# A change to a kernel

A Trainium2 kernel in Tile. Each change is traced through the code before it is run; then its result is given, and at the end why.

## The inputs

From the reference program:

~~~python
D_MODEL = 1024
BATCH = 1
SEQ = 512
DEPTH = 2
D_MIX = D_MODEL
CHUNK = 128
A_GROUPS = 4
A_WIDTH = D_MIX // 4
A_HEAD = A_WIDTH // A_GROUPS
B_GROUPS = 4
B_WIDTH = D_MIX // 4
CONV_W = 3
C_HEADS = 4
C_WIDTH = D_MIX // 2
C_HEAD = C_WIDTH // C_HEADS
ROPE_BASE = 10000.0
D_PROJ = 2 * A_WIDTH + 3 * B_WIDTH + 4 * C_WIDTH
D_FF = 2816
MACARON = 0.5
EPS = 1e-6
kernel_name = "hybrid_gmlp_shortconv_retention_macaron"
_drawn_inputs = setup_inputs
def setup_inputs(seed: int = 0) -> dict:
    key = jax.random.key(seed)
    ks = jax.random.split(key, 18)
    f32 = jnp.float32
    def w(k, shape, fan_in):
        return jax.random.normal(k, shape, f32) * (fan_in ** -0.5)
    def gain(k, shape):
        return 1.0 + 0.1 * jax.random.normal(k, shape, f32)
    return {
        "x": jax.random.normal(ks[0], (BATCH, SEQ, D_MODEL), f32),
        "ffn1_norm": gain(ks[1], (DEPTH, D_MODEL)),
        "ffn1_w_gate": w(ks[2], (DEPTH, D_MODEL, D_FF), D_MODEL),
        "ffn1_w_up": w(ks[3], (DEPTH, D_MODEL, D_FF), D_MODEL),
        "ffn1_w_down": w(ks[4], (DEPTH, D_FF, D_MODEL), D_FF),
        "mix_norm": gain(ks[5], (DEPTH, D_MODEL)),
        "w_in": w(ks[6], (DEPTH, D_MODEL, D_PROJ), D_MODEL),
        "gmlp_v_norm": gain(ks[7], (DEPTH, A_WIDTH)),
        "gmlp_w_s": w(ks[8], (DEPTH, A_GROUPS, CHUNK, CHUNK), CHUNK),
        "gmlp_b_s": 1.0 + 0.1 * jax.random.normal(ks[9], (DEPTH, A_GROUPS, CHUNK), f32),
        "conv_w": w(ks[10], (DEPTH, CONV_W, B_WIDTH), CONV_W),
        "ret_gn": gain(ks[11], (DEPTH, C_WIDTH)),
        "w_out": w(ks[12], (DEPTH, D_MIX, D_MODEL), D_MIX),
        "ffn2_norm": gain(ks[13], (DEPTH, D_MODEL)),
        "ffn2_w_gate": w(ks[14], (DEPTH, D_MODEL, D_FF), D_MODEL),
        "ffn2_w_up": w(ks[15], (DEPTH, D_MODEL, D_FF), D_MODEL),
        "ffn2_w_down": w(ks[16], (DEPTH, D_FF, D_MODEL), D_FF),
        "final_norm": gain(ks[17], (D_MODEL,)),
    }
def setup_inputs(seed=0):
    import zlib
    import numpy as np
    out = dict(_drawn_inputs(seed))
    spreads = {}
    factors = {}
    for name, (base, spread) in spreads.items():
        noise = np.random.default_rng([zlib.crc32(name.encode()), seed]).standard_normal(out[name].shape)
        drawn = base * np.exp(spread * noise) if base else spread * noise
        out[name] = __import__('jax').numpy.asarray(drawn.astype(out[name].dtype))
    for name, factor in factors.items():
        out[name] = (out[name] * factor).astype(out[name].dtype)
    return out
~~~

## The kernel

This version passes the check below.

~~~python
import math
from contextlib import ExitStack
import concourse.bass as bass
import concourse.tile as tile
from concourse import bass_utils, mybir
from concourse.masks import make_identity
from concourse._compat import with_exitstack
F32 = mybir.dt.float32
F32R = mybir.dt.float32r
AF = mybir.ActivationFunctionType
ALU = mybir.AluOpType
AX = mybir.AxisListType
P = 128
D = 1024
T = 512
DEPTH = 2
FF = 2816
KT = D // P
FT = FF // P
NCH = T // P
HEADS = 4
AG = 4
AH = 64
EPS = 1e-6
KP = KT // 2
FP = FT // 2
H = T // 2
CHUNKS = ((0, 2), (2, 4), (4, 6), (6, 8), (8, 11))
A11, A12, A22, S1, S2, S3, Z4 = range(7)
G1, GM, G2 = 0, 8, 16
GV, GN, CW = 24, 26, 30
PER = 36
NPAR = DEPTH * PER
C_COS, C_SIN, C_DEC, C_XI, C_ZETA = 0, 512, 1024, 1536, 2048
NCON = 2052
@with_exitstack
def trunk(ctx, tc, xt, w_gu1, w_dn1, w_in, w_out, w_gu2, w_dn2, w_last, par, con, wst, bst, gain, out):
    nc = tc.nc
    cpool = ctx.enter_context(tc.tile_pool(name="cpool", bufs=1))
    xpool = ctx.enter_context(tc.tile_pool(name="xpool", bufs=1))
    wpool = ctx.enter_context(tc.tile_pool(name="wpool", bufs=1))
    spool = ctx.enter_context(tc.tile_pool(name="spool", bufs=2))
    pp = ctx.enter_context(tc.tile_pool(name="pp", bufs=8, space=bass.MemoryType.PSUM))
    stage = {}
    def bank(name):
        return pp.tile([P, T], F32, tag="ps", name=name)
    def big(name, dt=F32):
        return stage["pool"].tile([P, 2 * T], dt, tag="h", name=name, bufs=11)
    uid = [0]
    def uniq(s):
        uid[0] += 1
        return f"{s}{uid[0]}"
    xp = [xpool.tile([P, 2 * T], F32, tag=f"x{m}", name=f"x{m}") for m in range(KP)]
    x = [xp[k // 2][:, (k % 2) * T : (k % 2 + 1) * T] for k in range(KT)]
    pcol = cpool.tile([P, NPAR], F32, name="pcol")
    nc.scalar.dma_start(pcol, par)
    pneg = cpool.tile([P, NPAR], F32, name="pneg")
    nc.vector.tensor_scalar(pneg, pcol, -1.0, None, ALU.mult)
    ones = cpool.tile([P, P], F32, name="ones")
    nc.vector.memset(ones, 1.0)
    mhalf = cpool.tile([P, 16], F32, name="mhalf")
    nc.vector.memset(mhalf, -0.5)
    table = cpool.tile([P, 1], F32, name="table")
    nc.scalar.copy(table, mhalf[:, 0:1])
    ident = cpool.tile([P, P], F32, name="ident")
    make_identity(nc, ident)
    def parts(hi, lo, src):
        nc.scalar.copy(hi, src)
        nc.vector.tensor_tensor(lo, src, hi.bitcast(F32), ALU.subtract)
    def load(src):
        n = src.shape[-1]
        raw = wpool.tile([P, 1024], F32, tag="pt", name=uniq("raw"), bufs=3)
        w = wpool.tile([P, 2048], F32R, tag="w2", name=uniq("w"), bufs=3)
        nc.sync.dma_start(raw[:, :n], src)
        parts(w[:, :n], w[:, 1024 : 1024 + n], raw[:, :n])
        return w[:, :1024], w[:, 1024:]
    C = KP * P
    def fetch(src):
        raw = wpool.tile([P, 5 * C], F32, tag="rawq", name=uniq("rawq"), bufs=2)
        s3 = src.rearrange("p (n c) -> p n c", n=4)
        two = raw[:, : 4 * C].rearrange("p (n s c) -> p n s c", n=2, s=2)
        nc.sync.dma_start(two[:, :, 1, :], s3[:, 3:4, :].broadcast_to([P, 2, C]))
        nc.gpsimd.dma_start(
            two[:, :, 1, :], src.rearrange("p (n s c) -> p n s c", n=2, s=2)[:, :, 0, :], accum_op=ALU.add
        )
        nc.sync.dma_start(two[:, :, 0, :], s3[:, :2, :])
        nc.sync.dma_start(raw[:, 4 * C :], s3[:, 2, :])
        return raw
    def forms(raw):
        s = [raw[:, i * C : (i + 1) * C] for i in range(5)]
        d = wpool.tile([P, 6 * C], F32R, tag="w3", name=uniq("wd"), bufs=2)
        hi, lo = d[:, : 3 * C], d[:, 3 * C :]
        two = lambda t: t.rearrange("p (n c) -> p n c", n=2)
        parts(two(hi[:, : 2 * C]), two(lo[:, : 2 * C]), two(raw[:, : 4 * C])[:, :, :C])
        parts(hi[:, 2 * C :], lo[:, 2 * C :], s[4])
        nc.vector.tensor_tensor(s[4], s[1], s[4], ALU.add)
        a = wpool.tile([P, 2048], F32R, tag="w2", name=uniq("wa"), bufs=3)
        parts(a[:, : 2 * C], a[:, 2 * C :], raw[:, 3 * C :])
        nc.vector.tensor_tensor(s[2], s[4], s[2], ALU.add)
        b = wpool.tile([P, 2048], F32R, tag="w2", name=uniq("wb"), bufs=3)
        parts(b[:, : 2 * C], b[:, 2 * C :], raw[:, C : 3 * C])
        part = lambda t, n, i: (t[:, i * C : (i + 1) * C], t[:, (n + i) * C : (n + i + 1) * C])
        return {1: part(d, 3, 0), 2: part(d, 3, 1), 3: part(d, 3, 2), 7: part(a, 2, 0), 6: part(a, 2, 1),
                5: part(b, 2, 0), 4: part(b, 2, 1)}
    def load_plain(src):
        raw = wpool.tile([P, 5 * C], F32, tag="rawq", name=uniq("rawp"), bufs=2)
        nc.sync.dma_start(raw[:, : 4 * C], src)
        d = wpool.tile([P, 6 * C], F32R, tag="w3", name=uniq("wd"), bufs=2)
        e = wpool.tile([P, 2048], F32R, tag="w2", name=uniq("we"), bufs=3)
        parts(d[:, : 3 * C], d[:, 3 * C :], raw[:, : 3 * C])
        parts(e[:, :C], e[:, C : 2 * C], raw[:, 3 * C : 4 * C])
        part = lambda t, n, i: (t[:, i * C : (i + 1) * C], t[:, (n + i) * C : (n + i + 1) * C])
        return part(d, 3, 0), part(d, 3, 1), part(d, 3, 2), part(e, 1, 0)
    def mm3(ps, ah, al, bh, bl, first, last, **kw):
        nc.tensor.matmul(ps, lhsT=ah, rhs=bh, start=first, stop=False, **kw)
        nc.tensor.matmul(ps, lhsT=ah, rhs=bl, start=False, stop=False, **kw)
        nc.tensor.matmul(ps, lhsT=al, rhs=bh, start=False, stop=last, **kw)
    split = parts
    state = {}
    warm_ps = bank("warm")
    xf = [None] * KP
    def form(m, i):
        return xf[m][:, i * H : (i + 1) * H], xf[m][:, (7 + i) * H : (8 + i) * H]
    def xh(k):
        return xf[k // 2][:, (k % 2) * T : (k % 2 + 1) * T]
    def xl(k):
        return xf[k // 2][:, 2 * T + (k % 2) * T : 2 * T + (k % 2 + 1) * T]
    def scratch(i, name):
        if stage["tags"] is None:
            return big(uniq(name))
        return stage["pool"].tile([P, 2 * T], F32, tag=stage["tags"][i], name=uniq(name), bufs=2)
    def gained(m, k, gcol, hi, lo, c):
        g = pcol[:, gcol + 2 * m + k : gcol + 2 * m + k + 1]
        src = x[2 * m + k][:, c]
        nc.scalar.activation(hi, src, AF.Copy, scale=g)
        nc.vector.scalar_tensor_tensor(lo, src, g, hi.bitcast(F32), ALU.mult, ALU.subtract)
    def norm_pair(m, gcol, sums):
        f = xpool.tile([P, 14 * H], F32R, tag=f"xf{m}", name=uniq("xf"))
        xf[m] = f
        if not sums:
            for k in range(2):
                gained(m, k, gcol, xh(2 * m + k), xl(2 * m + k), slice(0, T))
            return
        gained(m, 0, gcol, f[:, :H], f[:, 7 * H : 8 * H], slice(0, H))
        gained(m, 1, gcol, f[:, H : 3 * H], f[:, 8 * H : 10 * H], slice(0, T))
    def norm_sums(m, gcol):
        f, k = xf[m], 2 * m
        w = scratch(1, "xw")
        v = scratch(0, "xv")[:, :T]
        g = gcol + k
        nc.scalar.activation(v, x[k + 1], AF.Copy, scale=pcol[:, g + 1 : g + 2])
        a12, a22 = v[:, :H], v[:, H:]
        s1, s2, s3, z4 = [w[:, i * H : (i + 1) * H] for i in range(4)]
        nc.vector.scalar_tensor_tensor(s1, x[k][:, H:], pcol[:, g : g + 1], a22, ALU.mult, ALU.subtract)
        nc.vector.scalar_tensor_tensor(s2, x[k][:, :H], pneg[:, g : g + 1], s1, ALU.mult, ALU.add)
        nc.vector.scalar_tensor_tensor(s3, s2, -1.0, a22, ALU.mult, ALU.subtract)
        nc.vector.tensor_tensor(z4, s2, a12, ALU.add)
        parts(f[:, 3 * H : 7 * H], f[:, 10 * H :], w)
    def squares(m):
        sq = scratch(1, "sq")
        nc.scalar.activation(sq, xp[m], AF.Square)
        if m == 0:
            state["acc"] = spool.tile([P, T], F32, tag="acc", name=uniq("acc"), bufs=1)
            nc.vector.tensor_tensor(state["acc"], sq[:, :T], sq[:, T:], ALU.add)
        else:
            for i in range(2):
                nc.vector.tensor_tensor(state["acc"], state["acc"], sq[:, i * T : (i + 1) * T], ALU.add)
    def norm_columns():
        acc = state["acc"]
        ps = bank(uniq("pss"))
        for n in range(NCH):
            nc.tensor.matmul(ps[:, n : n + 1], lhsT=acc[:, n * P : (n + 1) * P], rhs=ones[:, 0:1], start=True, stop=True)
        ms = spool.tile([P, NCH], F32, tag="ms", name=uniq("ms"))
        nc.vector.tensor_scalar(ms, ps[:, :NCH], 1.0 / D, EPS, ALU.mult, ALU.add)
        rc = spool.tile([P, NCH], F32, tag="rc", name=uniq("rc"))
        nc.gpsimd.tensor_tensor(rc, ms, mhalf[:, :NCH], ALU.pow)
        state["rc"] = rc
    def norm_rows():
        rc = state["rc"]
        pr = bank(uniq("psr"))
        dg = scratch(1, "dg")
        for n in range(NCH):
            d = dg[:, n * P : (n + 1) * P]
            nc.vector.tensor_scalar(d, ident, rc[:, n : n + 1], None, ALU.mult)
            nc.tensor.matmul(pr[:, n * P : (n + 1) * P], lhsT=ones, rhs=d, start=True, stop=True)
        rr = spool.tile([P, T], F32, tag="rr", name=uniq("rr"), bufs=1)
        nc.scalar.copy(rr, pr)
        state["rr"] = rr
    MOVING = {1: A11, 2: A12, 3: Z4, 4: A22, 5: S1, 6: S2, 7: S3}
    WHEN = {1: 0, 2: 1, 6: 3, 5: 4, 7: 6, 3: 9, 4: 12}
    def product(ps, n, w, first, pairs=range(KP)):
        hi, lo = w[n]
        for m in pairs:
            bh, bl = form(m, MOVING[n])
            c = slice(m * P, (m + 1) * P)
            one = first and m == pairs[0]
            nc.tensor.matmul(ps, lhsT=hi[:, c], rhs=bh, start=one, stop=False, skip_group_check=True)
            nc.tensor.matmul(ps, lhsT=hi[:, c], rhs=bl, start=False, stop=False, skip_group_check=True)
            nc.tensor.matmul(ps, lhsT=lo[:, c], rhs=bh, start=False, stop=m == pairs[-1], skip_group_check=True)
    def block_down(p, l, w_dn, d, f0, hs, first, last):
        n = len(hs)
        raw = wpool.tile([P, 1024], F32, tag="pt", name=uniq("rawd"), bufs=3)
        w = wpool.tile([P, 12 * P], F32R, tag="wdn", name=uniq("wdn"), bufs=2)
        nc.sync.dma_start(raw[:, : n * P], w_dn[l, d, :, f0 * P : (f0 + n) * P])
        parts(w[:, : n * P], w[:, 6 * P : (6 + n) * P], raw[:, : n * P])
        for f in range(n):
            hi, lo = w[:, f * P : (f + 1) * P], w[:, (6 + f) * P : (7 + f) * P]
            mm3(p, hi, lo, hs[f][0], hs[f][1], first and f == 0, last and f == n - 1)
    def add_down(d, p):
        nc.vector.scalar_tensor_tensor(x[d], p, 0.5, x[d], ALU.mult, ALU.add)
    def gate_up(w_gu, first, others, tail, from_start=False):
        quads = [(p, j) for p in range(FP) for j in range(2)]
        steps = [(7 * q + t, 0, q, n) for q in range(len(quads)) for n, t in WHEN.items()]
        steps += [(t, 1, None, work) for t, work in others]
        steps.sort(key=lambda e: e[:2])
        live, gates, raws = {}, {}, {}
        def ahead(q):
            if q < len(quads) and q not in raws:
                raws[q] = fetch(w_gu[quads[q][0], quads[q][1]])
        def begin(q):
            p, j = quads[q]
            ahead(q)
            c = stage["pool"].tile([P, 2 * T], F32, tag="gu"[j], name=uniq("gu"[j]), bufs=2)
            live[q] = {"w": forms(raws[q]), "c": c}
            ahead(q + 1)
        def quarter(q, i):
            return live[q]["c"][:, i * H : (i + 1) * H]
        def psum(q, name):
            if name not in live[q]:
                live[q][name] = bank(uniq(name))[:, :H]
            return live[q][name]
        def matmuls(q, n, pairs=range(KP)):
            name = {1: "pa", 2: "pb", 3: "pc", 4: "pa", 5: "pc", 6: "pa", 7: "pa"}[n]
            fresh_bank = name not in live[q]
            product(psum(q, name), n, live[q]["w"], fresh_bank, pairs)
        def after(q, n):
            c11, c21, c12, c22 = [quarter(q, i) for i in range(4)]
            b = live[q]
            if n == 1:
                nc.scalar.copy(c11, b["pa"])
            elif n == 2:
                nc.vector.tensor_tensor(c11, b["pb"], c11, ALU.add)
            elif n == 6:
                nc.scalar.copy(c12, b["pa"])
            elif n == 5:
                nc.scalar.copy(c22, b["pc"])
            elif n == 7:
                nc.vector.tensor_tensor(c22, c22, b["pa"], ALU.subtract)
            elif n == 3:
                nc.vector.tensor_tensor(c12, b["pc"], c12, ALU.subtract)
            else:
                nc.scalar.copy(c21, b["pa"])
                done(q)
        def done(q):
            p, j = quads[q]
            c = live.pop(q)["c"]
            if j == 0:
                c3 = c.rearrange("p (f t) -> p f t", f=2)
                rr = state["rr"].unsqueeze(1).broadcast_to([P, 2, T])
                nc.vector.tensor_tensor(c3, c3, rr, ALU.mult)
                nc.scalar.activation(c, c, AF.Silu)
                nc.vector.tensor_tensor(c3, c3, rr, ALU.mult)
                gates[p] = c
            else:
                nc.vector.tensor_tensor(c, c, gates.pop(p), ALU.mult)
                h = stage["pool"].tile([P, 4 * T], F32R, tag="hp", name=uniq("h"), bufs=4)
                parts(h[:, : 2 * T], h[:, 2 * T :], c)
                for i in range(2):
                    first.append((h[:, i * T : (i + 1) * T], h[:, (2 + i) * T : (3 + i) * T]))
        if from_start:
            norms = start(w_gu, live, done)
            skip = lambda q, n: q < 2
        else:
            begin(0)
            begin(1)
            for m in range(KP):
                for q in (0, 1):
                    for n in (1, 2):
                        ps = psum(q, ("pa", "pb")[n - 1])
                        hi, lo = live[q]["w"][n]
                        bh, bl = form(m, MOVING[n])
                        c = slice(m * P, (m + 1) * P)
                        mm3(ps, hi[:, c], lo[:, c], bh, bl, m == 0, m == KP - 1, skip_group_check=True)
            for q in (0, 1):
                for n in (1, 2):
                    after(q, n)
            norms = [norm_columns, norm_rows]
            skip = lambda q, n: q < 2 and n < 3
        for _, kind, q, n in steps:
            if kind:
                n()
                continue
            if skip(q, n):
                continue
            if q not in live:
                begin(q)
            matmuls(q, n)
            if norms:
                norms.pop(0)()
            after(q, n)
        tail()
    def start(w_gu, live, done):
        for k in range(12):
            warm = warm_ps[:, (k % 4) * P : (k % 4 + 1) * P]
            nc.tensor.matmul(warm, lhsT=ones, rhs=ones, start=True, stop=True)
        pool = stage["pool"]
        extra = pool.tile([P, 4 * T], F32R, tag="hp", name="a21", bufs=4)
        a21 = [(extra[:, m * H : (m + 1) * H], extra[:, (4 + m) * H : (5 + m) * H]) for m in range(KP)]
        weights = {}
        for m in range(KP):
            nc.sync.dma_start(xp[m], xt[:, 2 * m : 2 * m + 2, :])
            norm_pair(m, G1, True)
            gained(m, 0, G1, a21[m][0], a21[m][1], slice(H, T))
            if m == 0:
                weights[0] = load_plain(w_gu[0, 0])
        weights[1] = load_plain(w_gu[0, 1])
        for j in range(2):
            b11, b21, b22, b12 = weights[j]
            ps = [bank(uniq("pg")) for _ in range(2)]
            for m in range(KP):
                c = slice(m * P, (m + 1) * P)
                kw = {"skip_group_check": True}
                for i, w in ((0, b21), (1, b22)):
                    hi, lo = xf[m][:, H : 3 * H], xf[m][:, 8 * H : 10 * H]
                    mm3(ps[i], w[0][:, c], w[1][:, c], hi, lo, m == 0, False, **kw)
                for i, w in ((0, b11), (1, b12)):
                    for t, a in ((slice(0, H), form(m, A11)), (slice(H, T), a21[m])):
                        mm3(ps[i][:, t], w[0][:, c], w[1][:, c], a[0], a[1], False, m == KP - 1, **kw)
            c = pool.tile([P, 2 * T], F32, tag="gu"[j], name=uniq("gu"[j]), bufs=2)
            for i in range(2):
                nc.scalar.copy(c[:, i * T : (i + 1) * T], ps[i])
            live[j] = {"c": c}
            for m in (2 * j, 2 * j + 1):
                norm_sums(m, G1)
        for m in range(KP):
            squares(m)
        def rows():
            norm_rows()
            done(0)
            done(1)
        return [lambda: None, norm_columns, rows]
    def schedule(l, w_dn, hs):
        def run(d, p0, p1):
            p = bank(uniq("pdn"))
            block_down(p, l, w_dn, d, 2 * p0, hs[2 * p0 : 2 * p1], True, True)
            add_down(d, p)
        return [
            (14 * p1 + 10 + 3.5 * d, lambda d=d, p0=p0, p1=p1: run(d, p0, p1))
            for p0, p1 in CHUNKS[:-1] for d in range(KT)
        ]
    def ffn(l, w_gu, w_dn, after):
        with tc.tile_pool(name=uniq("ffn"), bufs=1, reuse_waits="tile") as pool:
            stage["pool"], stage["tags"] = pool, "gu"
            hs, opened = [], {}
            p0, p1 = CHUNKS[-1]
            f0, f1, f2 = 2 * p0, 2 * p1 - 2, 2 * p1
            def open_block(d):
                opened[d] = bank(uniq("pdn"))
                block_down(opened[d], l, w_dn, d, f0, hs[f0:f1], True, False)
            others = schedule(l, w_dn, hs)
            others += [(14 * p1 + t, lambda d=d: open_block(d)) for d, t in enumerate((0, 3, 6, 7))]
            def tail():
                for d in range(KT):
                    if d in opened:
                        block_down(opened[d], l, w_dn, d, f1, hs[f1:f2], False, True)
                    else:
                        opened[d] = bank(uniq("pdn"))
                        block_down(opened[d], l, w_dn, d, f0, hs[f0:f2], True, True)
                    add_down(d, opened[d])
                    after(d)
            gate_up(w_gu[l], hs, others, tail, l == 0 and w_gu is w_gu1)
    def last_ffn(l, w_gu, w_dn):
        pool = ctx.enter_context(tc.tile_pool(name="last", bufs=1, reuse_waits="tile"))
        stage["pool"], stage["tags"] = pool, "gu"
        xtok, hs, ps = {}, [], {}
        p0, p1 = CHUNKS[-1]
        f0, nf = 2 * p0, 2 * (p1 - p0)
        deps = spool.tile([P, 1], F32, tag="deps", name=uniq("deps"))
        nc.vector.memset(deps, D * EPS)
        def turn(s):
            pt = [bank(uniq("pxt")) for _ in range(NCH)]
            for n in range(NCH):
                for j in range(4):
                    nc.tensor.transpose(pt[n][:, j * P : (j + 1) * P], x[4 * s + j][:, n * P : (n + 1) * P], ident)
            tok = [xpool.tile([P, 2 * T], F32, tag=f"x{2 * s + j}", name=uniq("xtok")) for j in range(2)]
            for n in range(NCH):
                xtok[n, s] = tok[n // 2][:, (n % 2) * T : (n % 2 + 1) * T]
                nc.scalar.copy(xtok[n, s], pt[n])
        def part(w, f, n, s):
            hi, lo = w
            t, c = slice(n * P, (n + 1) * P), slice(s * T, (s + 1) * T)
            if (n, s) not in ps:
                ps[n, s] = bank(uniq("pdn"))
            h = hs[f0 + f]
            mm3(ps[n, s], h[0][:, t], h[1][:, t], hi[:, c], lo[:, c], f == 0, f == nf - 1)
        def whole(f):
            w = load(w_last[f0 + f])
            for n in range(NCH):
                for s in range(2):
                    part(w, f, n, s)
        def tail():
            for s in range(2):
                turn(s)
            for f in range(nf - 3):
                whole(f)
            ws = [load(w_last[f0 + f]) for f in range(nf - 3, nf)]
            gt = pool.tile([P, 2 * T], F32, tag="g", name="gn", bufs=2)
            gn = [gt[:, s * T : (s + 1) * T] for s in range(2)]
            nc.sync.dma_start(gt, gain.broadcast_to([P, D]))
            nc.vector.tensor_scalar(gt, gt, D**0.5, None, ALU.mult)
            for n in range(NCH):
                ss = spool.tile([P, 2], F32, tag="ss", name=uniq("ss"))
                ot = pool.tile([P, 2 * T], F32, tag="u", name=uniq("o"), bufs=2)
                sq = pool.tile([P, 2 * T], F32, tag="g", name=uniq("sq"), bufs=2)
                o = [ot[:, s * T : (s + 1) * T] for s in range(2)]
                for s in range(2):
                    for f in range(nf - 3, nf):
                        part(ws[f - nf + 3], f, n, s)
                    y = xtok[n, s]
                    nc.vector.scalar_tensor_tensor(y, ps[n, s], 0.5, y, ALU.mult, ALU.add)
                    nc.scalar.activation(sq[:, s * T : (s + 1) * T], y, AF.Square, accum_out=ss[:, s : s + 1])
                    nc.vector.tensor_tensor(o[s], y, gn[s], ALU.mult)
                r = spool.tile([P, 1], F32, tag="r", name=uniq("r"))
                nc.vector.scalar_tensor_tensor(r, ss[:, 0:1], ss[:, 1:2], deps, ALU.add, ALU.add)
                rf = spool.tile([P, 1], F32, tag="rf", name=uniq("rf"))
                nc.gpsimd.tensor_tensor(rf, r, mhalf[:, 0:1], ALU.pow)
                nc.scalar.activation(o[0], o[0], AF.Copy, scale=rf)
                nc.vector.tensor_scalar(o[1], o[1], rf, None, ALU.mult)
                for s in range(2):
                    nc.sync.dma_start(out[n * P : (n + 1) * P, s * T : (s + 1) * T], o[s])
        gate_up(w_gu[l], hs, schedule(l, w_dn, hs), tail)
    def mixer(l, after):
        with tc.tile_pool(name=uniq("mix"), bufs=1, reuse_waits="tile") as pool:
            stage["pool"], stage["tags"] = pool, None
            mixing(l, after)
    def mixing(l, after):
        base = l * PER
        ct = wpool.tile([P, 6 * C], F32, tag="w3", name=uniq("ct"), bufs=2)
        nc.sync.dma_start(ct[:, :NCON], con)
        side = wpool.tile([P, 6 * C], F32, tag="w3", name=uniq("side"), bufs=2)
        rt, av = side[:, : 2 * T], side[:, 2 * T : 4 * T]
        wsm = wpool.tile([P, 12 * P], F32, tag="wdn", name=uniq("ws"), bufs=2)
        ws = wsm[:, : AG * P].rearrange("p (g t) -> p g t", g=AG)
        nc.sync.dma_start(ws, wst[l])
        bs = [wsm[:, AG * P + j * P : AG * P + (j + 1) * P] for j in range(2)]
        for g in range(AG):
            nc.sync.dma_start(
                bs[g // 2][(g % 2) * AH : (g % 2 + 1) * AH, :], bst[l, g : g + 1, :].broadcast_to([AH, P])
            )
        for g in range(AG):
            nc.gpsimd.affine_select(
                out=ws[:, g, :], in_=ws[:, g, :], compare_op=ALU.is_ge, fill=0.0, base=0,
                pattern=[[1, P]], channel_multiplier=-1,
            )
        def temp(name):
            return stage["pool"].tile([P, T], F32, tag="y", name=uniq(name), bufs=2)
        def project(block, name):
            hi, lo = load(w_in[l, block])
            p = bank(uniq(name))
            for k in range(KT):
                c = slice(k * P, (k + 1) * P)
                mm3(p, hi[:, c], lo[:, c], xh(k), xl(k), k == 0, k == KT - 1)
            return p
        def project_tokens(block, name):
            ps = [bank(uniq(name)) for _ in range(NCH)]
            for j in range(4):
                hi, lo = load(w_in[l, block + j])
                for n in range(NCH):
                    t = slice(n * P, (n + 1) * P)
                    for k in (2 * j, 2 * j + 1):
                        c = slice((k % 2) * T, (k % 2 + 1) * T)
                        mm3(ps[n], xh(k)[:, t], xl(k)[:, t], hi[:, c], lo[:, c], k == 0, k == KT - 1)
            return ps
        qk = [big(uniq("q")) for _ in range(2)] + [big(uniq("k")) for _ in range(2)]
        head = lambda w, h: qk[2 * w + h // 2][:, (h % 2) * T : (h % 2 + 1) * T]
        ahead = [project(0, "pqk")]
        norm_columns()
        ahead.append(project(1, "pqk"))
        norm_rows()
        rc, rr = state["rc"], state["rr"]
        for w in range(2):
            for h in range(HEADS):
                p = ahead.pop(0) if ahead else project(4 * w + h, "pqk")
                if w == 0 and h == 0:
                    nc.vector.tensor_tensor(rt[:, :T], ct[:, C_COS : C_COS + T], rr, ALU.mult)
                    nc.vector.tensor_tensor(rt[:, T : 2 * T], ct[:, C_SIN : C_SIN + T], rr, ALU.mult)
                o = head(w, h)
                s = temp("rs")
                nc.vector.tensor_tensor(o, p, rt[:, :T], ALU.mult)
                nc.vector.tensor_tensor(s[:64, :], p[64:, :], rt[64:, T : 2 * T], ALU.mult)
                nc.vector.tensor_tensor(s[64:, :], p[:64, :], rt[:64, T : 2 * T], ALU.mult)
                nc.vector.tensor_tensor(o, o, s, ALU.add)
        vt = [big(uniq("vt")) for _ in range(2)]
        tok = lambda tiles, n: tiles[n // 2][:, (n % 2) * T : (n % 2 + 1) * T]
        for n, p in enumerate(project_tokens(8, "pv")):
            nc.scalar.activation(tok(vt, n), p, AF.Copy, scale=rc[:, n : n + 1])
        sc = [big(uniq("sc")) for _ in range(2)]
        for n in range(NCH):
            p = bank(uniq("psc"))
            t = slice(n * P, (n + 1) * P)
            for h in range(HEADS):
                nc.tensor.matmul(p[:, h * P : (h + 1) * P], lhsT=head(1, h)[:, t], rhs=head(0, h)[:, t], start=True, stop=True)
            nc.vector.tensor_tensor(tok(sc, n), p, ct[:, C_DEC : C_DEC + T], ALU.mult)
        qx = qk[:2]
        for h in range(HEADS):
            nc.vector.tensor_tensor(
                qx[h // 2][:, (h % 2) * T + P : (h % 2 + 1) * T].rearrange("p (n t) -> p n t", n=NCH - 1),
                head(0, h)[:, P:].rearrange("p (n t) -> p n t", n=NCH - 1),
                ct[:, C_XI + h * P : C_XI + (h + 1) * P].unsqueeze(1).broadcast_to([P, NCH - 1, P]),
                ALU.mult,
            )
        kz = [big(uniq("kz")) for _ in range(2)]
        for n in range(NCH - 1):
            p = bank(uniq("pkt"))
            for h in range(HEADS):
                nc.tensor.transpose(p[:, h * P : (h + 1) * P], head(1, h)[:, n * P : (n + 1) * P], ident)
            nc.vector.tensor_tensor(
                tok(kz, n).rearrange("p (h d) -> p h d", h=HEADS),
                p.rearrange("p (h d) -> p h d", h=HEADS),
                ct[:, C_ZETA : C_ZETA + HEADS].unsqueeze(2).broadcast_to([P, HEADS, P]),
                ALU.mult,
            )
        ys = [None] * KT
        hi, lo = load(w_in[l, 16])
        hi2, lo2 = load(w_in[l, 17])
        for n in range(NCH):
            p = bank(uniq("pav"))
            t = slice(n * P, (n + 1) * P)
            for k in range(KT):
                wh, wl = (hi, lo) if k < 4 else (hi2, lo2)
                c = slice((k % 4) * 256, (k % 4 + 1) * 256)
                mm3(p[:, :256], xh(k)[:, t], xl(k)[:, t], wh[:, c], wl[:, c], k == 0, k == KT - 1)
            nc.scalar.activation(av[:, n * 256 : (n + 1) * 256], p[:, :256], AF.Gelu_apprx_tanh, scale=rc[:, n : n + 1])
        st = [big(uniq("st")) for _ in range(2)]
        for n in range(NCH - 1):
            p = bank(uniq("pkv"))
            for h in range(HEADS):
                c = slice(h * P, (h + 1) * P)
                nc.tensor.matmul(p[:, c], lhsT=tok(kz, n)[:, c], rhs=tok(vt, n)[:, c], start=True, stop=True)
            if n == 0:
                nc.scalar.copy(tok(st, 0), p)
            else:
                for h in range(HEADS):
                    c = slice(h * P, (h + 1) * P)
                    gamma = math.exp(P * math.log1p(-(2.0 ** (-5 - h))))
                    nc.vector.scalar_tensor_tensor(tok(st, n)[:, c], tok(st, n - 1)[:, c], gamma, p[:, c], ALU.mult, ALU.add)
        layernorm(av, av, NCH * AG, AH)
        sg = [big(uniq("sg")) for _ in range(2)]
        for n, p in enumerate(project_tokens(12, "pg")):
            nc.scalar.activation(tok(sg, n), p, AF.Silu, scale=rc[:, n : n + 1])
        for n in range(NCH):
            p = bank(uniq("pret"))
            t = slice(n * P, (n + 1) * P)
            for h in range(HEADS):
                c = slice(h * P, (h + 1) * P)
                nc.tensor.matmul(p[:, c], lhsT=tok(sc, n)[:, c], rhs=tok(vt, n)[:, c], start=True, stop=n == 0)
                if n:
                    nc.tensor.matmul(
                        p[:, c], lhsT=qx[h // 2][:, (h % 2) * T + n * P : (h % 2) * T + (n + 1) * P],
                        rhs=tok(st, n - 1)[:, c], start=False, stop=True,
                    )
            yn = temp("yn")
            layernorm(yn, p, HEADS, P)
            nc.vector.tensor_tensor(tok(sg, n), yn, tok(sg, n), ALU.mult)
        def conv(j):
            z = big(uniq("z"))
            p = project(18 + j, "pcg")
            nc.vector.tensor_tensor(z[:, :T], p, rr, ALU.mult)
            p = project(20 + j, "pxin")
            nc.vector.tensor_tensor(z[:, :T], p, z[:, :T], ALU.mult)
            nc.vector.tensor_tensor(z[:, :T], z[:, :T], rr, ALU.mult)
            w = lambda i: pcol[:, base + CW + 2 * i + j : base + CW + 2 * i + j + 1]
            o = z[:, T:]
            nc.vector.tensor_scalar(o, z[:, :T], w(2), None, ALU.mult)
            nc.vector.scalar_tensor_tensor(o[:, 1:], z[:, : T - 1], w(1), o[:, 1:], ALU.mult, ALU.add)
            nc.vector.scalar_tensor_tensor(o[:, 2:], z[:, : T - 2], w(0), o[:, 2:], ALU.mult, ALU.add)
            nc.vector.tensor_tensor(o, o, rr, ALU.mult)
            p = project(22 + j, "pbg")
            nc.vector.tensor_tensor(o, p, o, ALU.mult)
            y = big(uniq("yb"), F32R)
            split(y[:, :T], y[:, T:], o)
            ys[2 + j] = y
        conv(0)
        psv = [bank(uniq("psv")) for _ in range(2)]
        for g in range(AG):
            for n in range(NCH):
                nc.tensor.matmul(
                    psv[g // 2][(g % 2) * AH : (g % 2 + 1) * AH, n * P : (n + 1) * P],
                    lhsT=av[:, n * 256 + g * AH : n * 256 + (g + 1) * AH], rhs=ws[:, g, :], start=True, stop=True,
                )
        sv = big(uniq("sv"))
        for j in range(2):
            nc.vector.scalar_tensor_tensor(
                sv[:, j * T : (j + 1) * T].rearrange("p (n t) -> p n t", n=NCH),
                psv[j].rearrange("p (n t) -> p n t", n=NCH),
                pcol[:, base + GV + j : base + GV + j + 1],
                bs[j].unsqueeze(1).broadcast_to([P, NCH, P]),
                ALU.mult, ALU.add,
            )
        conv(1)
        for h in range(HEADS):
            p = bank(uniq("pyt"))
            for n in range(NCH):
                nc.tensor.transpose(p[:, n * P : (n + 1) * P], tok(sg, n)[:, h * P : (h + 1) * P], ident)
            y = big(uniq("yc"), F32R)
            g = pcol[:, base + GN + h : base + GN + h + 1]
            nc.scalar.activation(y[:, :T], p, AF.Copy, scale=g)
            nc.vector.scalar_tensor_tensor(y[:, T:], p, g, y.bitcast(F32)[:, :T], ALU.mult, ALU.subtract)
            ys[4 + h] = y
        for j in range(2):
            p = project(24 + j, "pu")
            u = temp("u")
            nc.vector.tensor_tensor(u, p, rr, ALU.mult)
            nc.scalar.activation(u, u, AF.Gelu_apprx_tanh)
            b = temp("ya")
            nc.vector.tensor_tensor(b, u, sv[:, j * T : (j + 1) * T], ALU.mult)
            y = big(uniq("yu"), F32R)
            split(y[:, :T], y[:, T:], b)
            ys[j] = y
        order = [4, 5, 6, 7, 2, 3, 0, 1]
        for d in range(KT):
            hi, lo = load(w_out[l, d])
            p = bank(uniq("pout"))
            for i, k in enumerate(order):
                c = slice(k * P, (k + 1) * P)
                mm3(p, hi[:, c], lo[:, c], ys[k][:, :T], ys[k][:, T:], i == 0, i == KT - 1)
            nc.vector.tensor_tensor(x[d], x[d], p, ALU.add)
            after(d)
    def layernorm(dst, src, groups, width):
        s3 = src.rearrange("p (g d) -> p g d", g=groups)
        d3 = dst.rearrange("p (g d) -> p g d", g=groups)
        n = groups * width
        mean = spool.tile([P, groups], F32, tag="mean", name=uniq("mean"))
        nc.vector.tensor_reduce(mean, s3, AX.X, ALU.add)
        nc.vector.tensor_scalar(mean, mean, 1.0 / width, None, ALU.mult)
        nc.vector.tensor_tensor(d3, s3, mean.unsqueeze(2).broadcast_to([P, groups, width]), ALU.subtract)
        sq = big(uniq("lsq"))
        nc.scalar.activation(sq[:, :n], dst, AF.Square)
        var = spool.tile([P, groups], F32, tag="var", name=uniq("var"))
        nc.vector.tensor_reduce(var, sq[:, :n].rearrange("p (g d) -> p g d", g=groups), AX.X, ALU.add)
        nc.vector.tensor_scalar(var, var, 1.0 / width, EPS, ALU.mult, ALU.add)
        rs = spool.tile([P, groups], F32, tag="rs", name=uniq("rs"))
        nc.gpsimd.tensor_tensor(rs, var, mhalf[:, :groups], ALU.pow)
        nc.vector.tensor_tensor(d3, d3, rs.unsqueeze(2).broadcast_to([P, groups, width]), ALU.mult)
    def part_and_squares(col, sums):
        def f(d):
            if d % 2:
                norm_pair(d // 2, col, sums)
                if sums:
                    norm_sums(d // 2, col)
                squares(d // 2)
        return f
    for l in range(DEPTH):
        base = l * PER
        ffn(l, w_gu1, w_dn1, part_and_squares(base + GM, False))
        mixer(l, part_and_squares(base + G2, True))
        if l + 1 < DEPTH:
            ffn(l, w_gu2, w_dn2, part_and_squares(base + PER + G1, True))
        else:
            last_ffn(l, w_gu2, w_dn2)
def _constants(np):
    half = P // 2
    inv = (np.float32(10000.0) ** (-np.arange(half, dtype=np.float32) / np.float32(half))).astype(np.float32)
    ang = np.arange(T, dtype=np.float32)[None, :] * inv[:, None]
    cos, sin = np.cos(ang).astype(np.float32), np.sin(ang).astype(np.float32)
    con = np.zeros((P, NCON), np.float32)
    con[:, C_COS : C_COS + T] = np.concatenate([cos, cos])
    con[:, C_SIN : C_SIN + T] = np.concatenate([sin, -sin])
    log_g = np.log1p(-np.exp2(-5.0 - np.arange(HEADS, dtype=np.float64)))
    i = np.arange(P, dtype=np.float64)
    diff = i[None, :] - i[:, None]
    scale = P**-0.5
    for h in range(HEADS):
        dec = np.where(diff >= 0, np.exp(log_g[h] * np.maximum(diff, 0.0)), 0.0) * scale
        con[:, C_DEC + h * P : C_DEC + (h + 1) * P] = dec
        con[:, C_XI + h * P : C_XI + (h + 1) * P] = np.exp(log_g[h] * (i + 1.0))[None, :]
        con[:, C_ZETA + h] = np.exp(log_g[h] * (P - 1 - i)) * scale
    return con
def _layout(np, inp):
    f = lambda n: np.asarray(inp[n])
    arrays = {"xt": f("x").reshape(T, KT, P).transpose(2, 1, 0)}
    for i in (1, 2):
        gu = np.stack([f(f"ffn{i}_w_{n}") for n in ("gate", "up")], 1).reshape(DEPTH, 2, KP, 2, P, FP, 2, P)
        gu = [gu[:, :, :, j, :, :, k].transpose(0, 4, 1, 3, 2, 5) for j, k in ((0, 0), (1, 0), (1, 1), (0, 1))]
        arrays[f"w_gu{i}"] = np.stack(gu, 4).reshape(DEPTH, FP, 2, P, 2048)
        dn = f(f"ffn{i}_w_down").reshape(DEPTH, FT, P, KT, P).transpose(0, 3, 2, 1, 4)
        arrays[f"w_dn{i}"] = dn.reshape(DEPTH, KT, P, FT * P)
    arrays["w_last"] = f("ffn2_w_down")[DEPTH - 1].reshape(FT, P, D)
    arrays["gain"] = f("final_norm").reshape(1, D)
    w = f("w_in")
    cols = lambda a, n: w[:, :, a : a + n]
    wide = lambda a, n, b: cols(a, n).reshape(DEPTH, b, KT // b, P, n).transpose(0, 1, 3, 2, 4).reshape(DEPTH, b, P, 1024)
    tall = lambda a, b: cols(a, b * P).reshape(DEPTH, KT, P, b, P).transpose(0, 3, 2, 1, 4).reshape(DEPTH, b, P, 1024)
    c0 = 1280
    arrays["w_in"] = np.concatenate(
        [tall(c0, 8), wide(c0 + 1024, 512, 4), wide(c0 + 1536, 512, 4), wide(256, 256, 2),
         tall(768, 4), tall(512, 2), tall(0, 2)], 1)
    arrays["w_out"] = f("w_out").reshape(DEPTH, KT, P, KT, P).transpose(0, 3, 2, 1, 4).reshape(DEPTH, KT, P, 1024)
    per = lambda a, n: a.reshape(n, P).T
    par = []
    for l in range(DEPTH):
        par += [per(f("ffn1_norm")[l], 8), per(f("mix_norm")[l], 8), per(f("ffn2_norm")[l], 8),
                per(f("gmlp_v_norm")[l], 2), per(f("ret_gn")[l], 4), per(f("conv_w")[l], 6)]
    arrays["par"] = np.concatenate(par, 1)
    arrays["con"] = _constants(np)
    arrays["wst"] = f("gmlp_w_s").transpose(0, 3, 1, 2)
    arrays["bst"] = f("gmlp_b_s")
    return arrays
_ARGS = ["xt", "w_gu1", "w_dn1", "w_in", "w_out", "w_gu2", "w_dn2", "w_last", "par", "con", "wst", "bst", "gain"]
def kernel(**inputs):
    import numpy as np
    import concourse.bacc as bacc
    from concourse.bass_utils import run_bass_kernel_spmd as run
    nc = bacc.Bacc("TRN2", target_bir_lowering=False, num_devices=1, dynamic_dma_scratch_size=4096)
    laid = _layout(np, inputs)
    arrays, args = {}, []
    for name in _ARGS:
        a = np.ascontiguousarray(laid[name])
        arrays[f"in_{name}"] = a
        args.append(nc.dram_tensor(f"in_{name}", a.shape, mybir.dt.from_np(a.dtype), kind="ExternalInput").ap())
    args.append(nc.dram_tensor("out_0", (T, D), F32, kind="ExternalOutput").ap())
    with tile.TileContext(nc) as tc:
        trunk(tc, *args)
    r = run(nc, [arrays], core_ids=[0])
    return r.results[0]["out_0"].reshape(1, T, D)
~~~

## The check

Each version is built for the chip and then run in the instruction-level simulator with its race detector on. The run must end, and the outputs must be finite and agree with the reference within bounds. A version can fail by a data race, a semaphore race, a deadlock, NaN or inf, wrong values, a read of memory that it has not written, or a refusal by the build. The simulator fills memory that was never written with NaN and refuses most reads of bytes that still belong to an earlier tile. Tile gives a tile its slot at its first write; tiles of one tag take their slots in the order in which the code first writes them, while other ready work may be reordered; a deadlock over slots is found when the kernel is built. The race detector takes semaphore waits and drains, with what follows from them, as order. Queue order serves between TensorE's matmuls and transposes, except in the row-tile case below; on another engine it does not order a compute instruction's write after an earlier compute instruction's read, whatever the distance. It also counts as data races, when nothing orders them, two engines on one PSUM bank and 32-partition quadrant, reads included; two matmuls from different row tiles of one tiling mode into one bank and quadrant; and two Pool instructions in which different Q7 cores both read or both write the same 16 partitions, the cores being counted from each operand's start partition. A wait on an engine's compute instruction covers its earlier compute instructions. Most reads of SBUF or PSUM bytes last written under another tensor's name are refused, padding included.

## Change 1, to the kernel above

~~~diff
--- before.py
+++ after.py
@@ -68,10 +68,11 @@
         nc.scalar.copy(hi, src)
         nc.vector.tensor_tensor(lo, src, hi.bitcast(F32), ALU.subtract)
     def load(src):
-        n = src.shape[-1]
+        n = src.shape[-1] * (src.shape[1] if len(src.shape) == 3 else 1)
         raw = wpool.tile([P, 1024], F32, tag="pt", name=uniq("raw"), bufs=3)
         w = wpool.tile([P, 2048], F32R, tag="w2", name=uniq("w"), bufs=3)
-        nc.sync.dma_start(raw[:, :n], src)
+        to = raw[:, :n] if len(src.shape) == 2 else raw[:, :n].rearrange("p (d c) -> p d c", d=src.shape[1])
+        nc.sync.dma_start(to, src)
         parts(w[:, :n], w[:, 1024 : 1024 + n], raw[:, :n])
         return w[:, :1024], w[:, 1024:]
     C = KP * P
@@ -128,6 +129,8 @@
     def scratch(i, name):
         if stage["tags"] is None:
             return big(uniq(name))
+        if i == 2:
+            return stage["pool"].tile([P, 4 * T], F32, tag="hp", name=uniq(name), bufs=4)
         return stage["pool"].tile([P, 2 * T], F32, tag=stage["tags"][i], name=uniq(name), bufs=2)
     def gained(m, k, gcol, hi, lo, c):
         g = pcol[:, gcol + 2 * m + k : gcol + 2 * m + k + 1]
@@ -178,7 +181,7 @@
     def norm_rows():
         rc = state["rc"]
         pr = bank(uniq("psr"))
-        dg = scratch(1, "dg")
+        dg = scratch(2, "dg")
         for n in range(NCH):
             d = dg[:, n * P : (n + 1) * P]
             nc.vector.tensor_scalar(d, ident, rc[:, n : n + 1], None, ALU.mult)
@@ -314,6 +317,8 @@
             if m == 0:
                 weights[0] = load_plain(w_gu[0, 0])
         weights[1] = load_plain(w_gu[0, 1])
+        for m in range(KP):
+            norm_sums(m, G1)
         for j in range(2):
             b11, b21, b22, b12 = weights[j]
             ps = [bank(uniq("pg")) for _ in range(2)]
@@ -330,15 +335,14 @@
             for i in range(2):
                 nc.scalar.copy(c[:, i * T : (i + 1) * T], ps[i])
             live[j] = {"c": c}
-            for m in (2 * j, 2 * j + 1):
-                norm_sums(m, G1)
         for m in range(KP):
             squares(m)
         def rows():
             norm_rows()
             done(0)
             done(1)
-        return [lambda: None, norm_columns, rows]
+        wait = lambda: None
+        return [wait] * 5 + [norm_columns] + [wait] * 2 + [rows]
     def schedule(l, w_dn, hs):
         def run(d, p0, p1):
             p = bank(uniq("pdn"))
@@ -360,9 +364,13 @@
             others = schedule(l, w_dn, hs)
             others += [(14 * p1 + t, lambda d=d: open_block(d)) for d, t in enumerate((0, 3, 6, 7))]
             def tail():
+                hi, lo = load(w_dn[l, :4, :, f1 * P : f2 * P].rearrange("d p c -> p d c"))
                 for d in range(KT):
                     if d in opened:
-                        block_down(opened[d], l, w_dn, d, f1, hs[f1:f2], False, True)
+                        for i in range(2):
+                            c = slice((2 * d + i) * P, (2 * d + i + 1) * P)
+                            h = hs[f1 + i]
+                            mm3(opened[d], hi[:, c], lo[:, c], h[0], h[1], False, i == 1)
                     else:
                         opened[d] = bank(uniq("pdn"))
                         block_down(opened[d], l, w_dn, d, f0, hs[f0:f2], True, True)
~~~

### Trace

**Step 1. The hunks.**
- `load`: `n` becomes `shape[-1] * shape[1]` for a 3-D source, and the DMA target gets a 3-D view. Tags `pt` and `w2` are touched.
- `scratch`: index 2 gives a `[P, 4*T]` F32 tile of tag `hp`, bufs 4.
- `norm_rows`: `dg` moves from tag `u` to tag `hp` (in the mixer it stays `big`).
- `start`: all four `norm_sums` come before the two product blocks; tags `g`, `u`, `xf`.
- `start`'s returned list: nine entries in place of three. This touches `pss`, `psr`, `rr` and `done(0)`, `done(1)`.
- `ffn.tail`: one `load` of four column blocks replaces four `block_down` calls on the open banks.

**Step 2. Is the 3-D load in bounds?** `w_dn` is `[DEPTH, KT, P, FT*P]` = `[2, 8, 128, 2816]`. `w_dn[l, :4, :, f1*P : f2*P]` has f1 = 20, f2 = 22, so columns 2560 to 2816, shape [4, 128, 256]. Rearranged it is [128, 4, 256]. `n` = 256 * 4 = 1024, which fills `raw` exactly. The view `"p (d c) -> p d c"` with d = 4 gives [128, 4, 256]. Partitions stay in dim 0 on the SBUF side, as the Trainium skill's DMA page demands, and the last dim is contiguous on both sides. No cast and no accumulate, so the sync queue is legal. Sources of the other callers are `w_in[l, block]`, `w_out[l, d]`, `w_last[f]`, all 2-D, where the factor is 1 and the plain target is used.

**Step 3. Does `parts` write everything that the tail reads?** `parts(w[:, :1024], w[:, 1024:2048], raw[:, :1024])` fills both halves. The tail reads `c = (2*d + i)*P`: d = 0, i = 0 gives 0..128; d = 3, i = 1 gives 896..1024. In the view, block d starts at 256*d and f1 + i at 128*i within it, so the slice is 256d + 128i, which agrees. The removed call used `hs[f1:f2]` with f 0 and 1, hence `hs[20]`, `hs[21]`; the new code indexes `hs[f1 + i]`. Each `done` with j = 1 appends two entries, so pair 10 gives exactly 20 and 21, appended at t = 7*21 + 12 = 159, before `tail()`.

**Step 4. Accumulation flags.** `open_block` ran `block_down(..., True, False)`: start on its first matmul, no stop. The new `mm3(..., False, i == 1)` never starts and stops on the last. Same order and values as the removed call. `opened` has keys 0 to 3 on entering the tail (times 154, 157, 160, 161 are all steps). For d = 4 the else branch is taken. Four open banks each belong to their own tile, so no start clears another's bits.

**Step 5. Could the long-lived `w2` tile starve its tag?** It is held from the load to d = 3. `w2` has 3 slots; quad 21's `a` and `b` are released by matmuls written before. Inside the loop `block_down` uses `pt` and `wdn`, and `after(d)` uses `xf`, `g`, `u`, `acc`. None takes `w2` until the mixer. The raw `pt` slot is freed after `parts`. No cycle.

**Step 6. Tags `g` and `u` in `start`.** Order of `g`: xv0..xv3, c0, then c2. Of `u`: xw0..xw3, c1, sq0..sq3, then c3. Each xv and xw dies within its `norm_sums`, needing only x and `pcol`. c0 lives until `done(1)` reads `gates.pop(0)`; c2 takes the other `g` slot. c1 lives until `done(1)`, and sq0..sq3 pass one after another through the remaining `u` slot; then c3 takes it. With c1 and c3 both live, a `dg` in `u` would be stuck; the diff places it in `hp`. c4 of tag `g` first comes at t = 28.

**Step 7. When do the norms run?** Quads 0 and 1 are skipped by `continue` before the pop. The products in order: t 14 (2,1), 15 (2,2), 17 (2,6), 18 (2,5), 20 (2,7), 21 (3,1), 22 (3,2), 23 (2,3), 24 (3,6), 25 (3,5), 26 (2,4). Pops 1 to 5 wait; pop 6, at t 21, is `norm_columns`; pops 7 and 8 wait; pop 9, at t 24, is `rows`. `done(2)` needs `state["rr"]` at t 26, and `rr` is set at t 24. `done(1)` frees c0 and c1 before t 28, when quad 4 needs a `g` slot. The first down block is at 38. `rc` is written at t 21 before `norm_rows` reads it. So the lateness is bounded properly, with two steps to spare.

**Step 8. PSUM banks in that window.** pss is first written at t 21 beside 2pa, 2pb, 2pc, 3pa: five live. 3pb at 22 makes six, psr at 24 seven, 3pc at 25 at most eight with pss counted. pss ends after `ms`, psr after the copy to `rr`, and neither needs a later bank. The warm bank and the four `pg` banks have finished users by then: the `c` copies depend on the product blocks and, for their slots in `g` and `u`, on the `norm_sums` written before them. Eight slots suffice, and even in rotation quad 4's pa reuses quad 2's, whose last reader is at t 26.

**Step 9. Tag `hp` with one more tile.** In `start`: a21, dg, h0, h1, h2, ... Four slots. a21 is last read by the `pg` matmuls, dg by the four matmuls of `norm_rows`, which precede h0 in code. h2 and h3 can thus take those two slots. h4 (t 75) needs h0, read by downs at 38 to 62.5. At the end: h8 at 131, h9 at 145 stand beside h6 and h7; h10 at 159 needs h6, whose last down is at 122 + 24.5 = 146.5. In other FFNs dg comes first, then h0, h1, h2, and h3 takes dg's slot. Only written columns 0..512 of dg are read, and the matmul stays F32 by F32 with `ones`. The slot's size is unchanged: 4*T*4 = 8192 bytes. `last_ffn` sets tags "gu" and its pool takes `hp` likewise; the mixer returns `big` first, before testing `i == 2`.

**Step 10. The earlier `norm_sums`.** They write `f[:, 3H:7H]` and `f[:, 10H:]`. The `pg` matmuls read `f[:, :H]`, `H:3H`, `7H:8H`, `8H:10H`: disjoint. Inputs `x[k]`, `x[k+1]` were loaded in the preceding loop over all m, and `pneg` is written at the top. The later `form` reads see the finished sums. `squares` still read `xp`, which nothing changes until the first add at t 38; `acc` is complete by then in code order, and Tile orders write after read across engines.

**Step 11. Weighing.** No fault was found. The riskiest accesses are the tail's `hi[:, c]` over the merged load, closed by `c = slice((2 * d + i) * P, ...)` against a 256-column block, and the slot for `dg`, closed by its move to `hp` with its readers ahead of `h`. The forecast is a pass, with a small remainder for an unforeseen build cycle.

Verdict before the run: it passes the check (chance of passing: 92 in 100).

### Result

The version passed the check.

## Why change 1 passed

A near version deadlocked:

~~~text
DeadlockException: Deadlock detected!
Tile wdn87_942 (needed by I-944, InstTensorCopy from kernel.py::68) is waiting for a slot of tag 'wdn' of pool 'wpool' (bufs=2); all of that tag's slots are held by wdn73_788, wdn77_850.
Tile rawd105_1158 (needed by I-1160, InstDMACopy from kernel.py::205) is waiting for a slot of tag 'pt' of pool 'wpool' (bufs=3); all of that tag's slots are held by rawd101_1096, rawd86_941, rawd91_1004.
Tile dg51_534 (needed by I-535, InstTensorScalarPtr from kernel.py::185) is waiting for a slot of tag 'u' of pool 'ffn1' (bufs=2); all of that tag's slots are held by u25_341, u40_452.
[cut]
~~~

From that version to this one:

~~~diff
--- before.py
+++ after.py
@@ -130,4 +130,6 @@
         if stage["tags"] is None:
             return big(uniq(name))
+        if i == 2:
+            return stage["pool"].tile([P, 4 * T], F32, tag="hp", name=uniq(name), bufs=4)
         return stage["pool"].tile([P, 2 * T], F32, tag=stage["tags"][i], name=uniq(name), bufs=2)
     def gained(m, k, gcol, hi, lo, c):
@@ -180,5 +182,5 @@
         rc = state["rc"]
         pr = bank(uniq("psr"))
-        dg = scratch(1, "dg")
+        dg = scratch(2, "dg")
         for n in range(NCH):
             d = dg[:, n * P : (n + 1) * P]
~~~

It could most easily have broken at `dg`. The change delays `rows` to the ninth entry of `[wait] * 5 + [norm_columns] + [wait] * 2 + [rows]`, so `norm_rows` is written at step 24 (quad 3, product 6). Quad 3's first product, at step 21, has by then written its `u` tile.

Tag `u` has two slots. Quad 1's tile stays held until `done(1)`, which follows `norm_rows()` in `rows`. Quad 3's is held until `done(3)`, later still. In the near version `dg = scratch(1, "dg")` asked for a third, and `done(1)`, which frees the first, needs the `rr` made from `dg`. The message says this: dg51_534 waits on `u`, held by u25_341 and u40_452, likely the tiles of quads 1 and 3. The waits on `wdn` and `pt` likely follow from it; the message is cut.

In the earlier passing kernel `rows` was third, at step 17, before quad 3 began. Here `scratch(2, "dg")` with `tag="hp"`, four slots, keeps it right: in `start`, a21, `dg` and h0 are the first three `hp` tiles. The deciding rule, that a tag's tiles take slots at first write in code order, comes from the check's text and agrees with the message.

On a chip. No chip run of this version is shown, and a pass in the simulator leaves that open.

The trace in hindsight. The forecast was right, and steps 6, 7 and 9 decided it: the two `u` slots held, `rows` at step 24, and the `hp` order. Step 6 named the near version's deadlock: "a `dg` in `u` would be stuck".

Step 5 is false at "None takes `w2` until the mixer". That fits only the `ffn1` tails: after layer 0's `ffn(l, w_gu2, w_dn2, ...)` comes layer 1's `ffn`, whose `begin(0)` takes `w2` through `forms`. The conclusion stands, since the merged tile's last reader is the d = 3 product.

Two details are also off, without effect. Step 6's "needing only x and `pcol`" leaves out `pneg`, which `norm_sums` reads for `s2`. Step 8 counts 2pb as live at step 21, though its last reader is `after(2, 2)` at step 15, so its count of banks is only an upper bound.

The other recounts agree: nine entries, at most eight banks, h10 at 159 after h6's last down at 146.5. The pass settles the remaining doubt about a build cycle.

To carry over. When a change delays a helper that takes a scratch tile, list which tiles of that tag are first written before its new place and whether freeing one of them needs the helper's result. If all slots are so held, another tag with a free slot, a larger `bufs` for its tag where space allows, or a place before one of those first writes can cure it.
